# Ordering of the weight loader's accumulating DMAs on the GpSimd queue

A Trainium2 kernel in Tile, reviewed for correctness before it was run.

## The reference

~~~python
import jax, jax.numpy as jnp
from jax import lax
import numpy as np
D_MODEL = 1024
BATCH = 1
SEQ = 512
DEPTH = 1
EPS = 1e-6
D_FF = 2816
FFN_RES_WEIGHT = 0.5
CONV_DIM = D_MODEL
CONV_K = 3
GLA_HEADS = 4
GLA_DK = D_MODEL // 2 // GLA_HEADS
GLA_DV = D_MODEL // GLA_HEADS
GLA_QK = GLA_HEADS * GLA_DK
GLA_V = GLA_HEADS * GLA_DV
GATE_RANK = 16
GATE_TAU = 16.0
CHUNK = 64
IN_SIZES = (CONV_DIM, CONV_DIM, CONV_DIM, GLA_QK, GLA_QK, GLA_V, GATE_RANK, GLA_V, D_MODEL, D_MODEL)
IN_COLS = sum(IN_SIZES)
SPLIT_POINTS = tuple(int(s) for s in np.cumsum(IN_SIZES)[:-1])
kernel_name = 'hybrid_conv_gla_macaron_block'
def rmsnorm(x, g):
    xf = x.astype(jnp.float32)
    y = xf * lax.rsqrt(jnp.mean(xf * xf, axis=-1, keepdims=True) + EPS)
    return (y * g.astype(jnp.float32)).astype(x.dtype)
def swiglu(x, w_gu, w_down):
    g, u = jnp.split(x @ w_gu, 2, axis=-1)
    return (jax.nn.silu(g) * u) @ w_down
def causal_short_conv(u, w):
    S = u.shape[1]
    up = jnp.pad(u, ((0, 0), (CONV_K - 1, 0), (0, 0)))
    out = up[:, 0:S] * w[0]
    for j in range(1, CONV_K):
        out = out + up[:, j:j + S] * w[j]
    return out
def gla_chunked(q, k, v, log_a):
    B, S = q.shape[0], q.shape[1]
    N = S // CHUNK
    f32 = jnp.float32
    def to_chunks(t):
        return t.reshape(B, N, CHUNK, GLA_HEADS, t.shape[-1]).transpose(0, 3, 1, 2, 4).astype(f32)
    qc = to_chunks(q) * (GLA_DK ** -0.5)
    kc, vc, gc = to_chunks(k), to_chunks(v), to_chunks(log_a)
    b = jnp.cumsum(gc, axis=3)
    b_last = b[:, :, :, -1:]
    b_ref = b[:, :, :, CHUNK // 2 - 1:CHUNK // 2]
    q_ref = qc * jnp.exp(b - b_ref)
    k_ref = kc * jnp.exp(b_ref - b)
    scores = jnp.einsum('bhnid,bhnjd->bhnij', q_ref, k_ref)
    causal = jnp.tril(jnp.ones((CHUNK, CHUNK), dtype=bool))
    scores = jnp.where(causal, scores, 0.0)
    o_intra = jnp.einsum('bhnij,bhnjv->bhniv', scores, vc)
    q_inter = q_ref * jnp.exp(b_ref)
    k_state = kc * jnp.exp(b_last - b)
    kv = jnp.einsum('bhncd,bhncv->nbhdv', k_state, vc)
    decay = jnp.exp(b_last[:, :, :, 0]).transpose(2, 0, 1, 3)
    def step(state, inp):
        dec, kv_n = inp
        return state * dec[..., None] + kv_n, state
    init = jnp.zeros((B, GLA_HEADS, GLA_DK, GLA_DV), f32)
    _, states = lax.scan(step, init, (decay, kv))
    o_inter = jnp.einsum('bhncd,nbhdv->bhncv', q_inter, states)
    o = o_intra + o_inter
    return o.transpose(0, 2, 3, 1, 4).reshape(B, S, GLA_HEADS, GLA_DV)
def hybrid_mixer(h, w_in, conv_w, gate_w_up, gate_b, gla_norm_g, w_out_conv, w_out_gla, w_o):
    B, S, _ = h.shape
    z = h @ w_in
    cb, cc, cu, q, k, v, g_lr, r, ga, gb = jnp.split(z, SPLIT_POINTS, axis=-1)
    y_conv = (cb * causal_short_conv(cc * cu, conv_w)) @ w_out_conv
    log_a = jax.nn.log_sigmoid((g_lr @ gate_w_up + gate_b).astype(jnp.float32)) / GATE_TAU
    o = gla_chunked(q.reshape(B, S, GLA_HEADS, GLA_DK),
                    k.reshape(B, S, GLA_HEADS, GLA_DK),
                    v.reshape(B, S, GLA_HEADS, GLA_DV),
                    log_a.reshape(B, S, GLA_HEADS, GLA_DK))
    o = o * lax.rsqrt(jnp.mean(o * o, axis=-1, keepdims=True) + EPS)
    o = o.reshape(B, S, GLA_V) * gla_norm_g.astype(jnp.float32)
    y_gla = (o.astype(h.dtype) * jax.nn.silu(r)) @ w_out_gla
    merged = jax.nn.sigmoid(ga) * y_conv + jax.nn.sigmoid(gb) * y_gla
    return merged @ w_o
def setup_inputs(seed: int = 0) -> dict:
    key = jax.random.key(seed)
    ks = jax.random.split(key, 20)
    f32 = jnp.float32
    def nrm(k, shape, fan_in):
        return jax.random.normal(k, shape, f32) * (fan_in ** -0.5)
    def gain(k, shape):
        return 1.0 + 0.02 * jax.random.normal(k, shape, f32)
    L = DEPTH
    return {
        'x': jax.random.normal(ks[0], (BATCH, SEQ, D_MODEL), f32),
        'norm_ffn1_g': gain(ks[1], (L, D_MODEL)),
        'ffn1_w_gu': nrm(ks[2], (L, D_MODEL, 2 * D_FF), D_MODEL),
        'ffn1_w_down': nrm(ks[3], (L, D_FF, D_MODEL), D_FF),
        'norm_mix_g': gain(ks[4], (L, D_MODEL)),
        'w_in': nrm(ks[5], (L, D_MODEL, IN_COLS), D_MODEL),
        'conv_w': nrm(ks[6], (L, CONV_K, CONV_DIM), CONV_K),
        'gate_w_up': nrm(ks[7], (L, GATE_RANK, GLA_QK), GATE_RANK),
        'gate_b': 0.1 * jax.random.normal(ks[8], (L, GLA_QK), f32),
        'gla_norm_g': gain(ks[9], (L, GLA_V)),
        'w_out_conv': nrm(ks[10], (L, CONV_DIM, D_MODEL), CONV_DIM),
        'w_out_gla': nrm(ks[11], (L, GLA_V, D_MODEL), GLA_V),
        'w_o': nrm(ks[12], (L, D_MODEL, D_MODEL), D_MODEL),
        'norm_ffn2_g': gain(ks[13], (L, D_MODEL)),
        'ffn2_w_gu': nrm(ks[14], (L, D_MODEL, 2 * D_FF), D_MODEL),
        'ffn2_w_down': nrm(ks[15], (L, D_FF, D_MODEL), D_FF),
        'final_norm_g': gain(ks[16], (D_MODEL,)),
    }
def reference(x, norm_ffn1_g, ffn1_w_gu, ffn1_w_down, norm_mix_g, w_in, conv_w, gate_w_up, gate_b,
              gla_norm_g, w_out_conv, w_out_gla, w_o, norm_ffn2_g, ffn2_w_gu, ffn2_w_down, final_norm_g):
    for l in range(DEPTH):
        x = x + FFN_RES_WEIGHT * swiglu(rmsnorm(x, norm_ffn1_g[l]), ffn1_w_gu[l], ffn1_w_down[l])
        x = x + hybrid_mixer(rmsnorm(x, norm_mix_g[l]), w_in[l], conv_w[l], gate_w_up[l], gate_b[l],
                             gla_norm_g[l], w_out_conv[l], w_out_gla[l], w_o[l])
        x = x + FFN_RES_WEIGHT * swiglu(rmsnorm(x, norm_ffn2_g[l]), ffn2_w_gu[l], ffn2_w_down[l])
    return rmsnorm(x, final_norm_g)
_drawn_inputs = setup_inputs
def setup_inputs(seed=0):
    import zlib
    import numpy as np
    out = dict(_drawn_inputs(seed))
    spreads = {}
    factors = {'norm_ffn1_g': 4.843,
     'norm_mix_g': 2.903,
     'gate_b': 4.974,
     'gla_norm_g': 101.154,
     'norm_ffn2_g': 36.029,
     'final_norm_g': 23.427}
    for name, (base, spread) in spreads.items():
        noise = np.random.default_rng([zlib.crc32(name.encode()), seed]).standard_normal(out[name].shape)
        drawn = base * np.exp(spread * noise) if base else spread * noise
        out[name] = __import__('jax').numpy.asarray(drawn.astype(out[name].dtype))
    for name, factor in factors.items():
        out[name] = (out[name] * factor).astype(out[name].dtype)
    return out
~~~

## The kernel before

This version passed the check below.

Parts that the change does not touch are left out, as marked.

~~~python
from contextlib import ExitStack
import concourse.bass as bass
import concourse.tile as tile
from concourse import mybir
from concourse.masks import make_identity
from concourse._compat import with_exitstack
F32 = mybir.dt.float32
F32R = mybir.dt.float32r
I32 = mybir.dt.int32
AF = mybir.ActivationFunctionType
ALU = mybir.AluOpType
ENG = mybir.EngineType
P = 128
S = 512
D = 1024
KD = D // P
DFF = 2816
KF = DFF // P
HEADS = 4
DK = 128
DV = 256
RANK = 16
CH = 64
NCH = S // CH
NTB = S // P
EPS = 1e-6
TAU = 16.0
CB, CC, CU, QO, KO, VO = 0, 1024, 2048, 3072, 3584, 4096
GL, RO, GA, GB = 5120, 5136, 6160, 7184
V_G1, V_GM, V_G2, V_GLA, V_CONV, V_GB = 0, 8, 16, 24, 32, 56
NVEC = 60
WARM = 10
ODD_FILL = 272
TAIL = 4
def k_parts(kt):
    return [(k0, min(8, kt - k0)) for k0 in range(0, kt, 8)]
def single(mat, kt, col):
    return [(mat, k0, nk, (col,), P) for k0, nk in k_parts(kt)]
def group(mat, kt, cols, slow=False):
    parts = [(0, 1), (1, 1)] if slow else [(0, 2)]
    parts += [(k0, 2) for k0 in range(2, kt, 2)]
    return [(mat, k0, nk, tuple(cols), P) for k0, nk in parts]
def wide(mat, kt, col):
    return [(mat, k0, 2, (col,), 512) for k0 in range(0, kt, 2)]
def full(mat, kt):
    return [(mat, k, 1, (0,), 1024) for k in range(kt)]
def unit_cols(u):
    return u[2] * len(u[3]) * u[4]
HW = 256
def order(firsts):
    seq = []
    n = len(firsts)
    for i, s in enumerate(firsts):
        if i == 0:
            seq += [(s, "m1"), (s, "p2")]
        seq += [(s, "q6"), (s, "p5"), (s, "q7")]
        if i + 1 < n:
            t = firsts[i + 1]
            seq += [(t, "m1"), (s, "p4")]
            seq += [(t, "p2"), (s, "p3")] if i + 2 < n else [(s, "p3")]
        else:
            seq += [(s, "p2"), (s, "p4"), (s, "p3")]
    return seq
PLAIN1, PLAIN2 = 4, 4
PLAN = []
STEPS = []
ENDS = []
def units(us):
    for u in us:
        STEPS.append((len(PLAN), None))
        PLAN.append(u)
def sets(mat, pairs):
    firsts = []
    for cols in pairs:
        firsts.append(len(PLAN))
        PLAN.extend((mat, 4 * j, 4, (c,), HW) for c in cols for j in range(2))
    STEPS.extend(order(firsts))
MSETS = [("ga", 0), ("gb", 0), ("conv", 0), ("ga", 1), ("conv", 1), ("gb", 1), ("conv", 2),
         ("conv", 3), ("cb", 0), ("cb", 1), ("r", 0), ("r", 1)]
WIDE = 2
SEQ = ("m1", "p5", "q6", "p2", "q7", "p3", "p4")
def wide_sets(mat):
    for w in range(WIDE):
        subs = []
        for u in range(2):
            subs.append(len(PLAN))
            PLAN.extend((mat, 8 * w + 4 * j + 2 * u, 2, (512 * c,), 512)
                        for c in range(2) for j in range(2))
        for p in SEQ:
            STEPS.extend((n, p) for n in subs)
def ffn_plan(up, down, plain, slow):
    units(group(up, KD, (0, DFF, P, DFF + P), slow))
    for f in range(2, plain):
        units(single(up, KD, f * P))
        units(single(up, KD, DFF + f * P))
    sets(up, [(s * HW, DFF + s * HW) for s in range(plain // 2, KF // 2)])
    wide_sets(down)
    units(full(down, KF)[8 * WIDE :])
    ENDS.append(len(STEPS))
def mixer_plan():
    units(group("w_in", KD, (QO, KO, QO + P, KO + P)))
    units(wide("w_in", KD, VO))
    for h in (2, 3):
        units(single("w_in", KD, QO + h * P))
        units(single("w_in", KD, KO + h * P))
    units(wide("w_in", KD, VO + 512))
    base = {"ga": GA, "gb": GB, "cb": CB, "r": RO}
    sets("w_in", [(CC + i * HW, CU + i * HW) if n == "conv" else
                  (base[n] + 2 * i * HW, base[n] + (2 * i + 1) * HW) for n, i in MSETS])
    for d in range(KD):
        units(single("w_out_conv", KD, d * P))
    sets("w_out_gla", [(4 * i * P, (4 * i + 2) * P) for i in range(2)])
    units(group("w_o", KD, (0, P, 2 * P, 3 * P)))
    for d in range(4, KD):
        units(single("w_o", KD, d * P))
    ENDS.append(len(STEPS))
ffn_plan("ffn1_w_gu", "ffn1_w_down", PLAIN1, True)
mixer_plan()
ffn_plan("ffn2_w_gu", "ffn2_w_down", PLAIN2, False)
def offset(n):
    return sum(P * unit_cols(u) for u in PLAN[:n])
@with_exitstack
def block_kernel(ctx: ExitStack, tc: tile.TileContext, xT, vecs, gf, gup, wgl, wts, out):
    nc = tc.nc
    front = ctx.enter_context(tc.tile_pool(name="front", bufs=1))
    keep = ctx.enter_context(tc.tile_pool(name="keep", bufs=1))
    ps = ctx.enter_context(tc.tile_pool(name="ps", bufs=6, space=bass.MemoryType.PSUM))
    pa = ctx.enter_context(tc.tile_pool(name="pa", bufs=2, space=bass.MemoryType.PSUM))
    cnt = [0]
    pools = {}
    def phase(odd, **bufs):
        stack = ExitStack()
        for n, b in bufs.items():
            pools[n] = stack.enter_context(
                tc.tile_pool(name=n if n != "small" else odd, bufs=b, reuse_waits="tile"))
        return stack
    def tile_of(pool, shape, dtype=F32):
        cnt[0] += 1
        return pools[pool].tile(shape, dtype, tag=pool, name=f"{pool}{cnt[0]}")
    def T(dtype=F32):
        return tile_of("tp", [P, S], dtype)
    def MM():
        cnt[0] += 1
        return ps.tile([P, S], F32, tag="mm", name=f"mm{cnt[0]}")
    def AUX():
        cnt[0] += 1
        return pa.tile([P, S], F32, tag="aux", name=f"aux{cnt[0]}")
    ones = front.tile([P, P], F32, tag="ones", name="ones")
    fill = front.tile([P, 24], F32, tag="fill", name="fill")
    nc.gpsimd.memset(fill, 0.0)
    nc.gpsimd.memset(ones, 1.0)
    warm = AUX()
    for i in range(WARM):
        nc.tensor.matmul(warm[:, :P], ones, ones, start=True, stop=True)
    warm_act = front.tile([P, 1], F32, tag="warm_act", name="warm_act")
    nc.scalar.activation(warm_act, ones[:, 0:1], AF.Silu)
    vec = front.tile([P, NVEC], F32, tag="vec", name="vec")
    nc.scalar.dma_start(vec, vecs)
    dram = ctx.enter_context(tc.tile_pool(name="dram", bufs=1, space=bass.MemoryType.DRAM))
    def big(name):
        return keep.tile([P, KD, S], F32, tag="X", name=name)
    XS = [big("X")]
    x = [XS[0][:, k] for k in range(KD)]
    for n, b in (("wh", 3), ("wl", 3), ("op", 14)):
        pools[n] = ctx.enter_context(tc.tile_pool(name=n, bufs=b))
    acc_row = ctx.enter_context(tc.tile_pool(name="acc_row", bufs=1))
    class Weights:
        def __init__(self, ahead):
            self.ahead = ahead
            self.issued = 0
            self.taken = 0
            self.end = 0
            self.ready = []
            self.raw = {}
            self.loads = {}
            self.sums = {}
        def phase(self, early, first=6):
            self.early = early
            lo, self.end = self.end, [e for e in ENDS if e > self.end][0]
            for i in range(lo, self.end):
                n, p = STEPS[i]
                if p == "m1":
                    self.loads.setdefault(max(lo, i - first), []).append(n)
                    first = 6
                    self.sums.setdefault(max(lo + 3, i - 3), []).append(n)
            self.fetch(lo)
        def fetch(self, at):
            inside = at < self.end and STEPS[at][1] is not None
            for n, p in STEPS[at : min(at + (3 if inside else self.early), self.end)]:
                if p is None and n not in self.raw:
                    self.raw[n] = self.dma(n)
                elif p is not None and not inside:
                    break
        def dma(self, n):
            u = PLAN[n]
            w = unit_cols(u)
            o = offset(n)
            t = tile_of("f", [P, 1024])
            nc.sync.dma_start(t[:, :w], wts[o : o + P * w].rearrange("(p n) -> p n", p=P))
            return t
        def add(self, out_, a):
            nc.gpsimd.dma_start(out_, a, accum_op=ALU.add)
        def issue(self):
            at = self.issued
            self.fetch(at)
            for n in self.loads.get(at, ()):
                self.raw[n] = [self.dma(n + i) for i in range(4)] + [tile_of("f", [P, 1024])]
            for n in self.sums.get(at, ()):
                a11, a12, a21, a22, s3 = self.raw[n]
                nc.vector.tensor_tensor(out=s3, in0=a11, in1=a21, op=ALU.add)
                self.add(a21, a22)
            n, p = STEPS[at]
            w = unit_cols(PLAN[n])
            if p is None:
                raw = self.raw[n]
            else:
                a11, a12, a21, a22, s3 = self.raw[n]
                raw = {"m1": a11, "p2": a12, "q6": a11, "p5": a21, "q7": s3, "p4": a22,
                       "p3": a12}[p]
            late = at >= len(STEPS) - TAIL or ENDS[0] - TAIL <= at < ENDS[0] - 2
            h = tile_of("op" if late else "wh", [P, 1024], F32R)
            l = tile_of("op" if late else "wl", [P, 1024], F32R)
            self.cast = nc.scalar.copy(h[:, :w], raw[:, :w]).ins
            nc.vector.tensor_tensor(out=l[:, :w], in0=raw[:, :w], in1=h[:, :w].bitcast(F32),
                                    op=ALU.subtract)
            if p == "m1":
                self.add(a11, a21)
            if p == "p2":
                self.add(a12, a11)
            self.issued += 1
            self.ready.append((h, l))
        def take(self, unit=None):
            n, p = STEPS[self.taken]
            assert unit is None or PLAN[n] == unit, (PLAN[n], unit)
            while self.issued < self.end and self.issued <= self.taken + self.ahead:
                self.issue()
            self.taken += 1
            return self.ready.pop(0)
    W = Weights(2)
    ident = front.tile([P, P], F32, tag="ident", name="ident")
    make_identity(nc, ident)
    ones_r = front.tile([P, P], F32R, tag="ones_r", name="ones_r")
    nc.gpsimd.tensor_copy(ones_r, ones)
    def mm3(o, wh, wl, ah, al, first, last):
        nc.tensor.matmul(o, wh, ah, start=first, stop=False)
        nc.tensor.matmul(o, wh, al, start=False, stop=False)
        nc.tensor.matmul(o, wl, ah, start=False, stop=last)
    def mm_single(mat, kt, col, ah, al):
        o = MM()
        for u in single(mat, kt, col):
            h, l = W.take(u)
            for i in range(u[2]):
                k = u[1] + i
                mm3(o, h[:, i * P : (i + 1) * P], l[:, i * P : (i + 1) * P],
                    ah[k], al[k], k == 0, k == kt - 1)
        return o
    def mm_group(mat, kt, cols, ah, al, extra=None, slow=False):
        o = [MM() for _ in cols]
        n = len(cols)
        for u in group(mat, kt, cols, slow):
            h, l = W.take(u)
            for i in range(u[2]):
                k = u[1] + i
                for j, (w, a) in enumerate(((h, ah), (h, al), (l, ah))):
                    for c in range(n):
                        s = (i * n + c) * P
                        nc.tensor.matmul(o[c], w[:, s : s + P], a[k], start=k == 0 and j == 0,
                                         stop=k == kt - 1 and j == 2)
                if extra is not None:
                    extra(k)
        return o
    def mm_wide(mat, kt, col, ah, al, extra=None):
        o = [MM() for _ in range(NTB)]
        for u in wide(mat, kt, col):
            h, l = W.take(u)
            for i in range(u[2]):
                k = u[1] + i
                wh = h[:, i * 512 : (i + 1) * 512]
                wl = l[:, i * 512 : (i + 1) * 512]
                for t in range(NTB):
                    a = ah[k][:, t * P : (t + 1) * P]
                    b = al[k][:, t * P : (t + 1) * P]
                    nc.tensor.matmul(o[t], a, wh, start=k == 0, stop=False)
                    nc.tensor.matmul(o[t], a, wl, start=False, stop=False)
                    nc.tensor.matmul(o[t], b, wh, start=False, stop=k == kt - 1)
                if extra is not None:
                    extra(k)
        return o
    def split(v):
        h = T(F32R)
        l = T(F32R)
        nc.scalar.copy(h, v)
        nc.vector.tensor_tensor(out=l, in0=v, in1=h.bitcast(F32), op=ALU.subtract)
        return h, l
    def halves(dtype):
        t = tile_of("op", [P, 1024], dtype)
        return t[:, :S], t[:, S:]
    class Norm:
        def __init__(self, goff):
            self.goff = goff
            self.h, self.l = [], []
        def add(self, k, sooner=False):
            xh, xl = self.h, self.l
            if k == 0:
                self.acc = acc_row.tile([P, S], F32, tag="acc", name=f"acc{self.goff}")
            if k % 2 == 0:
                xh.extend(halves(F32R))
                xl.extend(halves(F32R))
            g = vec[:, self.goff + k : self.goff + k + 1]
            if sooner and k == 0:
                nc.vector.tensor_scalar(out=xh[k], in0=x[k], scalar1=g, scalar2=None,
                                        op0=ALU.mult)
            else:
                nc.scalar.activation(xh[k], x[k], AF.Copy, scale=g)
            nc.vector.scalar_tensor_tensor(
                out=xl[k], in0=x[k], scalar=g, in1=xh[k].bitcast(F32),
                op0=ALU.mult, op1=ALU.subtract,
            )
            if k == 0:
                nc.scalar.activation(self.acc, x[k], AF.Square)
            else:
                sq = T()
                nc.scalar.activation(sq, x[k], AF.Square)
                nc.vector.tensor_tensor(out=self.acc, in0=self.acc, in1=sq, op=ALU.add)
        def finish(self):
            return rstd_rows([self.acc], D)[0]
    def rstd_rows(accs, width):
        n = len(accs)
        cnt[0] += 1
        i = cnt[0]
        def small(tag):
            t = front.tile([P, HEADS * 16], F32, tag=tag, name=f"{tag}{i}")
            return t[:, : 16 * n]
        v, s, r, q = small("st_v"), small("st_s"), small("st_r"), small("st_q")
        for a, acc in enumerate(accs):
            h, l = split(acc)
            st = AUX()
            nc.tensor.matmul(st, ones_r, h, start=True, stop=False)
            nc.tensor.matmul(st, ones_r, l, start=False, stop=True)
            t = T()
            nc.vector.transpose(t, st)
            nc.vector.tensor_scalar(
                out=v[:, 16 * a : 16 * (a + 1)],
                in0=t.rearrange("p (b c) -> p b c", c=32)[:, :, 0],
                scalar1=1.0 / width, scalar2=EPS, op0=ALU.mult, op1=ALU.add)
        newton_rsqrt(r, v, s, q)
        rows = []
        for a in range(n):
            t = T()
            nc.vector.tensor_copy(
                t.rearrange("p (b c) -> p b c", c=32),
                r[:, 16 * a : 16 * (a + 1)].unsqueeze(2).to_broadcast([P, 16, 32]))
            row = acc_row.tile([P, S], F32, tag="row", name=f"row{i}") if n == 1 else T()
            nc.vector.transpose(row, t)
            rows.append(row)
        return rows
    def newton_rsqrt(r, v, s, q):
        nc.scalar.activation(s, v, AF.Sqrt)
        nc.vector.reciprocal(s, s)
        nc.vector.tensor_tensor(out=q, in0=s, in1=s, op=ALU.mult)
        nc.vector.tensor_tensor(out=q, in0=q, in1=v, op=ALU.mult)
        nc.vector.tensor_scalar(out=q, in0=q, scalar1=-0.5, scalar2=1.5,
                                op0=ALU.mult, op1=ALU.add)
        nc.vector.tensor_tensor(out=r, in0=s, in1=q, op=ALU.mult)
    def mul(out_, a, b, eng=None):
        (eng or nc.vector).tensor_tensor(out=out_, in0=a, in1=b, op=ALU.mult)
    class Set:
        def __init__(self, group_, done):
            self.group = group_
            self.done = done
            self.bank = {}
            self.v = {}
        def run(self, p):
            b = {"m1": "b", "p2": "a", "q6": "b", "p5": "c", "q7": "b", "p4": "b", "p3": "c"}[p]
            fresh = b not in self.bank
            if fresh:
                self.bank[b] = MM()
            o = self.bank[b]
            bh, bl = self.group.get(p)
            h, l = W.take()
            for k in range(4):
                for e in range(2):
                    s = slice(k * HW + e * P, k * HW + (e + 1) * P)
                    t = slice(k * HW, (k + 1) * HW)
                    to = o[:, e * HW : (e + 1) * HW]
                    for j, (ww, aa) in enumerate(((h, bh), (h, bl), (l, bh))):
                        nc.tensor.matmul(to, ww[:, s], aa[:, t],
                                         start=fresh and k == 0 and e == 0 and j == 0,
                                         stop=k == 3 and j == 2, skip_group_check=True)
            if p == "m1" and self.forked:
                self.bank["a"] = MM()
                nc.scalar.copy(self.bank["a"], o)
            elif p in ("m1", "q6", "q7"):
                v = T()
                nc.scalar.copy(v, o)
                self.v[p] = v
            self.done(self, p)
        def first(self):
            if self.forked:
                return self.bank["a"]
            t = T()
            nc.vector.tensor_tensor(out=t, in0=self.bank["a"], in1=self.v["m1"], op=ALU.add)
            return t
    class Operands:
        ORDER = ("m1", "p2", "p5", "q6", "q7", "p4", "p3")
# ... lines 406 to 409 left out
        def sum(self, p):
            b = self.b
            v = b(*{"m1": (0, 0), "p2": (1, 0), "p5": (0, 0), "q6": (0, 0), "q7": (0, 1),
                    "p4": (1, 0), "p3": (1, 1)}[p])
            if p not in self.sums:
                self.sums.add(p)
                if p == "p5":
# ... lines 417 to 469 left out
    def run_sets(make, ahead=2, hooks={}):
        at = W.taken
        seq = []
        while STEPS[at + len(seq)][1] is not None and PLAN[STEPS[at + len(seq)][0]][4] == HW:
            seq.append(STEPS[at + len(seq)])
        sets = {n: None for n, _ in seq}
# ... lines 476 to 485 left out
    def ffn(up, down, norm, nxt, plain, at):
        xh, xl = norm.h, norm.l
        rows = []
        def finish(k):
            if k == at:
                rows.append(norm.finish())
        o = mm_group(up, KD, (0, DFF, P, DFF + P), xh, xl, extra=finish, slow=nxt is not None)
        row = rows[0]
        xn, xn_tile = {}, []
        def normed(j, l):
            if (j, l) not in xn:
                t = slice(l * HW, (l + 1) * HW)
                if not xn:
                    xn_tile.append(tile_of("hidw", [P, 4, 4, HW]))
                v = xn_tile[0][:, len(xn)]
# ... lines 501 to 511 left out
        def new_hid():
            i = len(hid)
            if i < 4 * WIDE:
                if i % 4 == 0:
                    wides.append(tile_of("hidw", [P, 8, S]))
                hid.append(wides[-1][:, 2 * (i % 4) : 2 * (i % 4) + 2])
            else:
                hid.append(tile_of("hid", [P, 2, S]))
            return hid[-1]
# ... lines 521 to 544 left out
        def up_set(i):
            h = new_hid()
            def done(s, p):
# ... lines 548 to 560 left out
                if p == "p3":
# ... lines 562 to 564 left out
                    mul(h[:, :, HW:], pair(s.u2), pair(g2))
                    if nxt is None and i < KD:
                        natural(i)
                    for w in range(WIDE):
# ... lines 569 to 582 left out
    def natural(i):
        X = XS[-1]
# ... lines 585 to 588 left out
    def down_product(us, split_hid, downs, nxt):
        X = XS[-1]
# ... lines 591 to 595 left out
        S_ = {}
        def add(c, l, t, bank, scale):
            at = 2 * l + t, c
            if nxt is not None and at not in S_:
                S_[at] = T()
                nc.scalar.activation(S_[at], bank, AF.Copy, scale=2 * scale)
                return
            if nxt is not None:
                nc.vector.scalar_tensor_tensor(out=S_[at], in0=bank, scalar=2 * scale,
                                               in1=S_[at], op0=ALU.mult, op1=ALU.add)
# ... lines 606 to 609 left out
        A = [MM(), MM()]
        def run_wide(w):
# ... lines 612 to 614 left out
            for at, p in enumerate(SEQ):
                for q in SEQ[at : at + 2]:
                    ops.make(q)
                n = {"m1": "b", "p2": "a", "q6": "b", "p5": "c", "q7": "b", "p4": "b",
                     "p3": "c"}[p]
                fresh = n not in used
                used.add(n)
                o = banks[n]
# ... lines 623 to 650 left out
        for w in range(WIDE):
            C = run_wide(w)
        gr = []
        for e in range(0 if nxt else 2):
            g = acc_row.tile([P, S], F32, tag=("acc", "row")[e], name=f"gr{e}")
# ... lines 656 to 675 left out
        hl = [split_hid(k) for k in range(KF - TAIL, KF, 2)]
        if nxt is not None:
            def back(i):
                o_ = MM()
# ... lines 680 to 685 left out
            for e in range(2):
                for t in range(NTB):
                    for i in range(TAIL):
                        mm(t, e, KF - TAIL + i, w[i], hl[i // 2])
                    if e == 1 and t % 2 == 0:
                        turned = halves(F32)
                    to = turned[t % 2] if e else S_[t, e]
                    nc.vector.tensor_tensor(out=to, in0=o[t][e], in1=S_[t, e], op=ALU.add)
                    S_[t, e] = to
# ... lines 695 to 700 left out
        def blocks(t):
            return t.rearrange("p (d i) -> p d i", i=P)
        last = NTB - 1
        def part(t, e, acc):
            for i in range(TAIL):
# ... lines 706 to 726 left out
        def store(t):
# ... lines 728 to 731 left out
            nc.scalar.activation(ys[t][1], ys[t][1], AF.Copy, scale=r)
            (nc.scalar if t == last else nc.sync).dma_start(out[t, 1], ys[t][1])
        with tc.manual_schedule(engines={ENG.PE, ENG.DVE, ENG.Activation}):
            early = front.tile([P, 1], F32, tag="early", name="early")
            nc.scalar.activation(early, hl[-1][1][:, 1, 0:1].bitcast(F32), AF.Square)
            nc.scalar.activation(early, early, AF.Sqrt)
            for t in range(NTB):
                sm = front.tile([P, 8], F32, tag="fin", name=f"fin{t}", bufs=2)
# ... lines 740 to 747 left out
                rstd(t)
            store(last)
    def mixer(norm, nxt):
        xh, xl = norm.h, norm.l
        cpool = pools["small"]
        xs = dram.tile([KD, P, S], F32, tag="xs", name="xs")
        gates_d = {n: dram.tile([KD, P, S], F32, tag=n, name=n) for n in ("ga", "gb")}
        for k in range(NTB):
            nc.gpsimd.dma_start(xs[k], x[k])
        Y = [tile_of("y", [P, 2, S + 2]) for _ in range(4)]
        def flat(i):
# ... lines 759 to 761 left out
        QK = [two(0), two(1)] + [tile_of("qk", [P, 2, S]) for _ in range(2)]
# ... lines 763 to 765 left out
        def G_tile(i, dtype=F32):
            cnt[0] += 1
            return pools["g"].tile([P, S], dtype, tag=f"g{i}", name=f"g{i}_{cnt[0]}")
        sc = pools["g"].tile([P, S], F32, tag="sc", name="sc")
        reset = pools["g"].tile([P, S], F32, tag="reset", name="reset")
        gup_w = pools["g"].tile([P, S], F32R, tag="gup_w", name="gup_w")
        glr = pools["g"].tile([P, S], F32R, tag="glr", name="glr")
        stt2 = cpool.tile([P, DV], F32, tag="stt2", name="stt2")
        mask = cpool.tile([P, P], I32, tag="mask", name="mask")
        maskf = T()[:, :P]
        nc.gpsimd.memset(maskf, 1.0)
        nc.gpsimd.affine_select(
            out=maskf, in_=maskf, pattern=[[1, P]], compare_op=ALU.is_ge, fill=0.0,
            base=0, channel_multiplier=-1,
        )
        nc.gpsimd.tensor_copy(mask, maskf)
        nc.gpsimd.memset(reset, 1.0)
        nc.gpsimd.memset(reset.rearrange("p (c t) -> p c t", t=CH)[:, :, 0:1], 0.0)
        nc.gpsimd.memset(sc, 0.0)
        gl_raw = T()[:, : KD * RANK].rearrange("p (k r) -> p k r", r=RANK)
        nc.sync.dma_start(gl_raw, wgl)
# ... lines 787 to 804 left out
        def gate_k(k):
            if k < NTB:
                norm.late[k]()
                nc.gpsimd.dma_start(xs[NTB + k], x[NTB + k])
            if k == 5:
                rows.append(norm.finish())
# ... lines 811 to 815 left out
        row2 = acc_row.tile([P, S], F32, tag="acc", name="row2")
# ... lines 817 to 830 left out
        X = XS[-1]
        done_k = set()
        def normed(j, l):
            for k in range(4 * j, 4 * j + 4):
                if k not in done_k:
                    done_k.add(k)
                    nc.vector.scalar_tensor_tensor(
# ... lines 838 to 845 left out
        E, M, KS, EX, QS = (G_tile(i) for i in range(5))
        KX4 = EX.rearrange("p (a b t) -> p a b t", a=2, t=CH)
        QX, KX = KX4[:, 0], KX4[:, 1]
        sm = cpool.tile([P, 2, NCH], F32, tag="sm", name="sm")
        sm4 = sm.rearrange("p a (b e) -> p a b e", e=2)
        d2s = cpool.tile([P, NTB], F32, tag="d2", name="d2")
        ST = [M[:, :DV], M[:, DV:], stt2]
        vs = cpool.tile([P, 16 * HEADS], F32, tag="vs", name="vs")
# ... lines 854 to 912 left out
        def state(h):
            v = vt[h // 2]
            for t in range(NTB - 1):
# ... lines 916 to 920 left out
                if t == 0:
                    nc.vector.tensor_copy(ST[0], kv[:, hc])
                else:
                    nc.vector.scalar_tensor_tensor(out=ST[t], in0=ST[t - 1],
                                                   scalar=d2s[:, t : t + 1], in1=kv[:, hc],
                                                   op0=ALU.mult, op1=ALU.add)
        O = [two(0), two(1), None, None]
# ... lines 928 to 980 left out
        OB = []
        def move():
# ... lines 983 to 987 left out
            for i in range(4):
                nc.gpsimd.memset(Y[i][:, :, :2], 0.0)
        hooks = {
            (0, "m1"): [lambda: scores(1)], (0, "q6"): [lambda: state(1)],
# ... lines 992 to 1043 left out
        def cb_done(i):
            def done(s, p):
# ... lines 1046 to 1052 left out
                t = quarter(s, p)
                if t is not None:
                    c = y[p == "q7"][:, :, half(p != "p2")]
                    mul(c, pair(t), c)
            return done
        def quarter(s, p):
            bank, v = s.bank, s.v
            if p not in ("p2", "q7", "p3"):
                return None
            if p == "p2":
                return s.first()
            t = T()
            if p == "q7":
                nc.vector.scalar_tensor_tensor(out=t, in0=bank["c"], scalar=-1.0, in1=v["q7"],
                                               op0=ALU.mult, op1=ALU.subtract)
            else:
                nc.vector.tensor_tensor(out=t, in0=bank["c"], in1=v["q6"], op=ALU.add)
            return t
        def act_done(func, use):
            def done(s, p):
                if p == "p4":
                    t = T()
                    nc.scalar.activation(t, s.bank["b"], func or AF.Copy, scale=-1.0)
                else:
                    t = quarter(s, p)
                    if t is None:
                        return
                    if p == "p2" and s.forked:
                        r = T()
                        nc.scalar.activation(r, t, func or AF.Copy)
                        t = r
                    elif func is not None:
                        nc.scalar.activation(t, t, func)
                use(int(p in ("p4", "q7")), int(p in ("q7", "p3")), t)
# ... lines 1087 to 1120 left out
        def gate(name, d, l=None, t=None):
            t = T() if t is None else t
            if l is None:
                nc.sync.dma_start(t, gates_d[name][d])
            else:
                nc.sync.dma_start(pair(t), gates_d[name][d : d + 2, :, half(l)].rearrange(
                    "e p t -> p e t"))
            return t
        def sigmoid(t):
            with tc.issue_after(W.cast):
                nc.scalar.activation(t, t, AF.Sigmoid)
        c_h, c_l = parts([Y[i][:, :, 2:] for i in range(4)])
        m = [two(d // 2)[:, d % 2] for d in range(KD)]
        n64 = [front.tile([P, HEADS * 16], F32, tag=t, name=f"{t}o") for t in
# ... lines 1135 to 1139 left out
        AT = {3: "m1", 4: "p2", 6: "p5"}
        gb = {}
        ga = [gate("ga", d) for d in range(2)]
        x_old = [QK[2 + i][:, j] for i in range(2) for j in range(2)] + [
            pools["g"].tile([P, S], F32, tag=t, name=f"{t}_x") for t in ("sc", "reset", "gup_w", "glr")]
# ... lines 1145 to 1148 left out
        for d in range(KD):
# ... lines 1150 to 1158 left out
            if d < HEADS:
                tr, orow = (E, M) if d % 2 else (KS, QS)
                nc.vector.tensor_copy(
                    tr.rearrange("p (b c) -> p b c", c=32),
# ... lines 1163 to 1168 left out
            if d < 4:
                early_gate(0, d % 2, d // 2, vt[1][d])
            else:
                early_gate(1, d % 2, (d - 4) // 2, (E, M, KS, EX)[d - 4])
        oo.sum("q6")
        sigmoid(gb_new.pop())
        m_h, m_l = [None] * KD, [None] * KD
        def gla_done(i):
            def done(s, p):
                if not (i == 1 and p in ("q6", "p5", "q7")):
                    finish_late()
                if p not in ("p2", "q7", "p4", "p3"):
                    return
                a, l = int(p in ("p4", "q7")), int(p in ("q7", "p3"))
                d = 4 * i + 2 * a
                g = gb[i, a, l]
                if p == "p4":
                    nc.vector.scalar_tensor_tensor(out=g, in0=s.bank["b"], scalar=-1.0, in1=g,
                                                   op0=ALU.mult, op1=ALU.mult)
                else:
                    mul(g, quarter(s, p), g)
                y = two(d // 2)
# ... lines 1191 to 1212 left out
    FFN = dict(f=10, hidw=2, hid=3, tp=9)
    with phase("small1", **FFN):
        W.phase(1)
        n1 = Norm(V_G1)
# ... lines 1217 to 1224 left out
        ffn("ffn1_w_gu", "ffn1_w_down", n1, nm, PLAIN1, 5)
    with phase("small2", f=10, tp=6, v=4, qk=2, g=1, y=4, small=1):
        W.phase(4, 5)
        n2 = Norm(V_G2)
        mixer(nm, n2)
    with phase("small3", **FFN):
        W.phase(5)
        ffn("ffn2_w_gu", "ffn2_w_down", n2, None, PLAIN2, 5)
def kernel(**inputs):
# ... lines 1234 to 1261 left out
    args = [nc.dram_tensor(n, a.shape, _mybir.dt.from_np(a.dtype), kind="ExternalInput").ap()
            for n, a in arrays.items()]
    args.append(nc.dram_tensor("y", (NTB, 2, P, 512), _mybir.dt.float32, kind="ExternalOutput").ap())
    with _tile.TileContext(nc) as tc:
        block_kernel(tc, *args)
    r = _run(nc, [arrays], core_ids=[0])
# ... lines 1268 to 1270 left out
~~~

## The change

The weight loader forms the block sums for its Strassen-like products in place, with accumulating DMAs issued from GpSimd. The change remembers the last such DMA and places each new one behind it with `tc.issue_after`. The scheduler then emits the accumulates in the order in which the loader asks for them, with scheduling edges only and no added semaphore waits.

~~~diff
--- before.py
+++ after.py
@@ -173,8 +173,9 @@
             self.ready = []
             self.raw = {}
             self.loads = {}
             self.sums = {}
+            self.last = None
         def phase(self, early, first=6):
             self.early = early
             lo, self.end = self.end, [e for e in ENDS if e > self.end][0]
             for i in range(lo, self.end):
@@ -198,9 +199,10 @@
             t = tile_of("f", [P, 1024])
             nc.sync.dma_start(t[:, :w], wts[o : o + P * w].rearrange("(p n) -> p n", p=P))
             return t
         def add(self, out_, a):
-            nc.gpsimd.dma_start(out_, a, accum_op=ALU.add)
+            with tc.issue_after(self.last) if self.last is not None else ExitStack():
+                self.last = nc.gpsimd.dma_start(out_, a, accum_op=ALU.add).ins
         def issue(self):
             at = self.issued
             self.fetch(at)
             for n in self.loads.get(at, ()):
~~~

## The check

The check is the build for the chip, then a run in the instruction-level simulator with its race detector on. The run must end, and the outputs must be finite and agree with the reference within bounds. The ways it can end:

A. it passes
B. a data race: two accesses to the same memory (SBUF, PSUM or DRAM) that nothing orders, a PSUM bank conflict among them
C. a semaphore race: a wait that different increments can meet, or an increment or clear that is not ordered with a wait and can change what the wait sees
D. deadlock or hang: instructions wait on each other for ever, whether the build finds the cycle, the simulator stops, or the run times out
E. NaN or inf turns up in an output or on the way
F. wrong values: finite, but they differ from the reference by more than the check allows
G. a read of memory that was never written or still holds another tile's data, or an access out of bounds
H. the build refuses the kernel: no space, an operand or instruction that the hardware rules do not allow, or a check of the builder such as low-precision accumulation
I. the chip stops the program with an error

## The review, before the run

**What changes.** `add` keeps `self.last` and traces each accumulate inside `tc.issue_after(self.last)`. Every accumulate thus gets a NoSync edge to the previous one on the Pool queue. Data, operands and semaphores stay as they were. The conditional `with` falls back to an empty `ExitStack()` the first time, and `.ins` is already used that way by `self.cast`. The only new risk is ordering: code order may conflict with reordering that the tile slots require.

**Races and values.** The data dependencies between `add(a21, a22)`, `add(a11, a21)` and `add(a12, a11)` and their readers are still tracked by Tile. A NoSync edge removes none of them. PSUM, shapes and numerics are untouched.

**Slots of tag `f`.** All three phases use `f=10`. A set takes five tiles: four loads and `s3`. `s3` gets its slot at its first write, the `tensor_tensor` in the `sums` loop. A set's `a11` stays live at least until `add(a12, a11)` at its p2 step. Its `a12` stays live until p3, which follows that same add.

**Middle of `sets`: safe.** For successive sets s, t, u the steps run t m1, s p4, t p2, s p3, t q6, t p5, t q7, u m1. The sum for u is three steps before u m1, at t q6, after t's p2 add. The chain order agrees with the data order, and u's five tiles take the five slots of s.

**First set, and the two-set `w_out_gla`: safe.** The order is m1, p2, q6, and the next set's sum falls at q6, again after the p2 add.

**Wide to wide: safe.** With i at the third sub's m1, the sums fall at i-3 and i-2, during p3 and p4. Both earlier p2 adds are already behind them.

**Mixer sets to `w_out_conv`: safe.** Plain units follow, so no sum precedes the last p2 add.

**Last FFN set into `wide_sets`: the doubtful place.** `order` ends the last set t with q6, p5, q7, p2, p4, p3. Let i be the m1 step of wide sub n0, with n1's m1 at i+1.

- i-6 (t q6): n0's four loads.
- i-5 (t p5): n1's four loads.
- i-3 (t p2): first n0's sum, meaning `s3 = a11 + a21` then `self.add(a21, a22)`; afterwards t's cast and `self.add(a12, a11)`.

First writes of one tag follow code order, so the eight loads take slots before n0's `s3`. The preceding set is fully released by its p3. Before t's p2 add, t can release `a21`, `s3` and `a22`, the last by running p4's casts early. It cannot release `a11` or `a12`. That leaves 2 + 8 = 10 live tiles in 10 slots, so n0's `s3` has none.

The old version survives because t's p2 add can be scheduled ahead of n0's sum. It needs only t's tiles, it frees `a11`, and `s3` takes that slot.

The new edge forbids this and closes a cycle:

1. t's `add(a12, a11)` must follow n0's `add(a21, a22)`, by `issue_after`.
2. n0's `add(a21, a22)` overwrites `a21`, so it must follow the `tensor_tensor` that reads `a21` into `s3`.
3. That `tensor_tensor` needs a slot for `s3`.
4. The slot comes only from t's `a11` or `a12`, and both wait for t's `add(a12, a11)`.

No instruction outside the cycle can free a tenth slot. n1's tiles cannot be released either, since their sums come later in the chain. The conflict arises in the first FFN, after its nine sets, and the scheduler should find it at build time.

**Least trusted place.** `add` under `issue_after`, at the step where the `sums` loop runs just before the last set's p2 add. The remaining doubt is whether slot allocation strictly follows code order across the loads and `s3`.

A 7%, B 1%, C 1%, D 88%, E 0%, F 1%, G 1%, H 1%, I 0%.

Forecast: D

## The result

The version deadlocked.

~~~text
DeadlockException: Deadlock detected!
Tile f316_2342 (needed by I-2444, InstTensorTensor from kernel.py::212) is waiting for a slot of tag 'f' of pool 'f' (bufs=10); all of that tag's slots are held by f277_2044, f278_2046, f312_2334, f313_2336, f314_2338, f315_2340, f319_2372, f320_2374, f321_2376, f322_2378.
Tile op397_2829 (needed by I-2831, InstTensorCopy from kernel.py::467) is waiting for a slot of tag 'op' of pool 'op' (bufs=14); all of that tag's slots are held by op126_756, op127_757, op351_2608, op352_2609, op353_2612, op354_2613, op359_2651, op360_2652, op367_2691, op368_2692, op375_2734, op376_2735, op391_2788, op392_2789.
If the tiles on a line above must be live at the same time, raise bufs= for their tag or give some of them another tag.
  line 1267, in kernel: with _tile.TileContext(nc) as tc:
~~~

## The repair

A later version passed the same check. Against the failing version:

~~~diff
--- before.py
+++ after.py
@@ -168,19 +168,19 @@
         def __init__(self, ahead):
             self.ahead = ahead
             self.issued = 0
             self.taken = 0
             self.end = 0
             self.ready = []
             self.raw = {}
             self.loads = {}
             self.sums = {}
-            self.last = None
+            self.first = {}
         def phase(self, early, first=6):
             self.early = early
             lo, self.end = self.end, [e for e in ENDS if e > self.end][0]
             for i in range(lo, self.end):
                 n, p = STEPS[i]
                 if p == "m1":
                     self.loads.setdefault(max(lo, i - first), []).append(n)
                     first = 6
                     self.sums.setdefault(max(lo + 3, i - 3), []).append(n)
@@ -193,46 +193,47 @@
                 elif p is not None and not inside:
                     break
         def dma(self, n):
             u = PLAN[n]
             w = unit_cols(u)
             o = offset(n)
             t = tile_of("f", [P, 1024])
             nc.sync.dma_start(t[:, :w], wts[o : o + P * w].rearrange("(p n) -> p n", p=P))
             return t
-        def add(self, out_, a):
-            with tc.issue_after(self.last) if self.last is not None else ExitStack():
-                self.last = nc.gpsimd.dma_start(out_, a, accum_op=ALU.add).ins
+        def add(self, out_, a, after=None):
+            with ExitStack() if after is None else tc.issue_after(after):
+                return nc.gpsimd.dma_start(out_, a, accum_op=ALU.add).ins
         def issue(self):
             at = self.issued
             self.fetch(at)
             for n in self.loads.get(at, ()):
                 self.raw[n] = [self.dma(n + i) for i in range(4)] + [tile_of("f", [P, 1024])]
             for n in self.sums.get(at, ()):
                 a11, a12, a21, a22, s3 = self.raw[n]
                 nc.vector.tensor_tensor(out=s3, in0=a11, in1=a21, op=ALU.add)
-                self.add(a21, a22)
+                self.first[n] = self.add(a21, a22)
             n, p = STEPS[at]
             w = unit_cols(PLAN[n])
             if p is None:
                 raw = self.raw[n]
             else:
                 a11, a12, a21, a22, s3 = self.raw[n]
                 raw = {"m1": a11, "p2": a12, "q6": a11, "p5": a21, "q7": s3, "p4": a22,
                        "p3": a12}[p]
             late = at >= len(STEPS) - TAIL or ENDS[0] - TAIL <= at < ENDS[0] - 2
             h = tile_of("op" if late else "wh", [P, 1024], F32R)
             l = tile_of("op" if late else "wl", [P, 1024], F32R)
             self.cast = nc.scalar.copy(h[:, :w], raw[:, :w]).ins
             nc.vector.tensor_tensor(out=l[:, :w], in0=raw[:, :w], in1=h[:, :w].bitcast(F32),
                                     op=ALU.subtract)
             if p == "m1":
-                self.add(a11, a21)
+                twin = n + 4 if STEPS[at + 1] == (n + 4, "m1") else n
+                self.add(a11, a21, self.first[twin])
             if p == "p2":
                 self.add(a12, a11)
             self.issued += 1
             self.ready.append((h, l))
         def take(self, unit=None):
             n, p = STEPS[self.taken]
             assert unit is None or PLAN[n] == unit, (PLAN[n], unit)
             while self.issued < self.end and self.issued <= self.taken + self.ahead:
                 self.issue()
~~~

## Which parts matter

Each of these was run through the same check:

- only the part of the repair at lines 202 to 204 (from `def add(self, out_, a):`) of the failing version: passed the check

## Why

The fault is the chain in `add`. `with tc.issue_after(self.last)` puts every accumulating DMA behind the one traced just before it, whichever weights the two belong to. Near the end of the FFN's sets, that order contradicts the order in which the ten slots of tag `f` must be released.

**Code order.** Let t be the last set before `wide_sets`, and let n0 and n1 be the first two wide subs. Counting t's m1 as step 0, the steps are t m1, s p4, s p3, t q6, t p5, t q7, t p2, t p4, t p3, n0 m1.

- n0's four loads are issued six steps before its m1, at t q6.
- n1's four loads are issued one step later, at t p5.
- n0's sum comes three steps before its m1, at the start of `issue` for t p2.
- In that call the order is n0's `tensor_tensor` into `s3`, then `self.add(a21, a22)`, then t's p2 cast, then t's `self.add(a12, a11)`.

**The slots.** The waiter is the instruction from `kernel.py::212`, the sum whose first write gives `s3` its slot. Its tile f316 directly follows f312 to f315, n0's four loads. f319 to f322 come one `issue` call later, separated only by the two tiles h and l. Only wide subs have m1 steps side by side, so these are n1's loads.

That makes eight live tiles. The other two are the adjacent f277 and f278, which fit t's `a11` and `a12`. f279 to f281 are no longer held.

**The cycle.** t's `a11` and `a12` are released only after `add(a12, a11)`, and `a12` only after the p3 cast as well. That add stands after the waiter in code order. Before the change it could be scheduled first, releasing `a11` for `s3`.

The new edge places it behind n0's `add(a21, a22)`. That add overwrites `a21`, so it must follow the sum that reads `a21`. The sum itself waits for a slot, which closes the cycle.

**The repair.** The part at lines 202 to 204, run alone, passed. It gives `add` an optional `after` and drops the running chain. With the callers unchanged, no edge is added at all, which is the scheduling freedom of the passing version. This is a cure: the false ordering is gone, while the tracked data dependencies still order each accumulate against its readers and writers.

`self.first` and `twin` have no share in the cure. They reintroduce a narrow edge, from the `add(a11, a21)` of each set or wide sub back to its own or its twin's first add. Neither end of that edge is a p2 add, and the full repair passed with it.

**Not settled.** The second waiter, op397, needs a slot for an instruction at line 467, which is left out. It carries a later instruction number than the sum, and both waits disappear with the same three lines. It is therefore probably a consequence, but its own path is not shown. That f277 and f278 are t's `a11` and `a12` is inferred from adjacency and from what t still has to hold; the tile counter was not followed through the omitted lines. Raising `bufs` for `f` is not run.

## On a chip

The build stopped while leaving `TileContext`, so no program existed that could harm a chip. The cycle is a real one for this order and ten slots, not a mere objection of the checker; this rests on the tool message and the code.

## The review in hindsight

The forecast was right, and the review named the transition, the tiles and the cycle. The deciding step was "That leaves 2 + 8 = 10 live tiles in 10 slots, so n0's `s3` has none", joined to the observation that in the same `issue` call the sum is traced before t's `self.add(a12, a11)`. The tool's list agrees: two adjacent older tiles, two groups of four, and an `s3` waiting at line 212.

The review also explained why the earlier version survived: t's p2 add could be scheduled ahead of n0's sum. That made the new edge, rather than the slot count, the cause.

"No instruction outside the cycle can free a tenth slot" is right in substance and loose only in wording: all ten slots were already held, so what was missing was any free slot. The second waiter, on tag `op`, was not foreseen, but its line is left out.

## What to carry to other kernels

An ordering edge that adds no semaphore can still deadlock a build, when it forbids a reordering that slot release depended on. When chaining instructions in code order, find each place where one group's first instruction is traced before the previous group's last releasing instruction, and count live tiles against `bufs` there. Check transitions between loop patterns apart from the steady state, and add edges only between the instructions that need them.
